# A change to a kernel

A Trainium2 kernel in raw Bass. Each change is traced through the code before it is run; then its result is given, and at the end why.

## The inputs

From the reference program:

~~~python
D_MODEL = 1024
BATCH = 1
SEQ = 512
DEPTH = 1
HEAD_DIM = 64
NSA_HEADS = 8
NSA_KV_HEADS = 2
NSA_GROUP = NSA_HEADS // NSA_KV_HEADS
CMP_BLOCK = 32
CMP_STRIDE = 16
CMP_HIDDEN = 256
SLC_BLOCK = 64
N_SELECT = 16
WINDOW = 512
NSA_Q_BLOCK = 64
N_BRANCH = 3
CONV_CHANNELS = 256
CONV_WIDTH = 31
GLA_HEADS = 4
GLA_KEY_DIM = 128
GLA_VALUE_DIM = 256
GLA_GATE_RANK = 16
GLA_TAU = 16.0
GLA_CHUNK = 64
REL_BUCKETS = 32
REL_MAX_DIST = 128
D_FF = -(-8 * D_MODEL // (3 * 256)) * 256
PLE_DIM = 256
EPS = 1e-6
NEG = -1e30
BIG = 1e30
D_MIX = NSA_HEADS * HEAD_DIM + CONV_CHANNELS + GLA_VALUE_DIM
IN_SPLITS = (
    NSA_HEADS * HEAD_DIM,
    NSA_KV_HEADS * HEAD_DIM, NSA_KV_HEADS * HEAD_DIM,
    NSA_KV_HEADS * HEAD_DIM, NSA_KV_HEADS * HEAD_DIM,
    NSA_KV_HEADS * HEAD_DIM, NSA_KV_HEADS * HEAD_DIM,
    NSA_HEADS * N_BRANCH,
    2 * CONV_CHANNELS,
    GLA_KEY_DIM, GLA_KEY_DIM, GLA_VALUE_DIM,
    GLA_GATE_RANK,
    GLA_VALUE_DIM,
)
D_IN = sum(IN_SPLITS)
def setup_inputs(seed=0):
    out = dict(first_inputs(seed))
    for name, value in second_inputs(seed + 1).items():
        if name != "x":
            out[name + "_2"] = value
    return out
def setup_inputs(seed=0):
    import zlib
    import numpy as np
    out = dict(_drawn_inputs(seed))
    spreads = {}
    factors = {'cmp_pos_k': 24.436,
     'cmp_b1_k': 64.0,
     'cmp_pos_v': 3.146,
     'cmp_b1_v': 8.0,
     'conv_b': 5.1,
     'conv_ln_g': 3.04,
     'conv_ln_b': 8.0,
     'gla_b_alpha': 8.0,
     'gla_norm_g': 3.86,
     'ple_norm_g': 6.85,
     'ctx_2': 3.646,
     'c_ctx_2': 5.158,
     'norm1_g_2': 3.135,
     'norm2_g_2': 15.519,
     'decay_w2_2': 46.031,
     'iclr_a2_2': 7.875,
     'k_k_2': 200.0,
     'k_a_2': 5.39,
     'gn_g_2': 64.0,
     'gn_b_2': 200.0,
     'fourier_g_2': 40.168,
     'ffn_conv_b_2': 38.456}
    for name, (base, spread) in spreads.items():
        noise = np.random.default_rng([zlib.crc32(name.encode()), seed]).standard_normal(out[name].shape)
        drawn = base * np.exp(spread * noise) if base else spread * noise
        out[name] = jnp.asarray(drawn.astype(out[name].dtype))
    for name, factor in factors.items():
        out[name] = (out[name] * factor).astype(out[name].dtype)
    return out
~~~

## The kernel

This version passes the check below. Parts that the changes do not touch are left out, as marked.

~~~python
import math
from contextlib import ExitStack, contextmanager
import numpy as np
import concourse.bass as bass
from concourse import mybir
F32 = mybir.dt.float32
ALU = mybir.AluOpType
ACT = mybir.ActivationFunctionType
AX = mybir.AxisListType
P = 128
D = 1024
KT = D // P
S = 512
CTX = 256
T2 = CTX + S
EPS = 1e-6
NEG = -1e30
NPAIR = 4
# ... lines 19 to 22 left out
C = 64
NCH = S // C
TOEP = 639
STREAM = [("in1", 17), ("ada", 24), ("out1", 8), ("ada6", 4), ("ffn1", 2 * FT), ("pleproj", 2), ("down1", 24),
# ... lines 27 to 44 left out
        self.eng, self.sem, self.total, self.index, self.per = eng, sem, 0, None, 0
    def did(self, ins):
        ins.then_inc(self.sem, 1)
        self.total += 1
    def wait(self, engine=None):
        value = self.total if self.index is None else self.index * self.per + self.total
        (engine or self.eng).wait_ge(self.sem, value)
# ... lines 52 to 55 left out
    def link(self, ins):
        self.did(ins)
        self.wait()
# ... lines 59 to 64 left out
        self.index, self.total = None, start + n * per
class Events:
    def __init__(self, sem, tag, orders, alone=()):
        self.sem_of, self.first, self.given = {}, {}, {}
# ... lines 69 to 77 left out
    def of(self, name):
        if name in self.given:
            g = self.given[name]
            assert self.totals[g[0]] == self.first[name] + g[1] and g[1] < g[2], name
            self.totals[g[0]] += 1
            g[1] += 1
        return self.sem_of[name]
    def __call__(self, name, k):
        return self.sem_of[name], self.first[name] + k
def view(ap, offset, dims):
    return bass.AP(ap.tensor, ap.offset + offset, [list(ap.ap[0])] + [list(d) for d in dims])
def build(nc, A, out, upto=99, dump=None, nunits=NUNITS_PAD):
    with ExitStack() as ctx:
        sem_of = {}
        def sem(name):
            if name not in sem_of:
                sem_of[name] = ctx.enter_context(nc.semaphore(name))
            return sem_of[name]
# ... lines 96 to 98 left out
        ps = [psum[:, b, :] for b in range(8)]
# ... lines 100 to 115 left out
            def remainder(self):
                return Region(self.at, self.end)
# ... lines 118 to 120 left out
        ones = base.take(P)
        ones64 = base.take(P)
        cols = base.take(NCOLS)
        xT = base.take(KT, S)
        hT = base.take(KT, T2)
        sqr = base.take(KT, S)
        mod = base.take(48, 2)
        gains = base.take(3, KT)
        omka = base.take(4)
        rstd = base.take(512)
        rstd2 = base.take(512)
        eps = base.take(1)
        eps_rw = base.take(1)
        def col(name, i=0, n=1):
            return cols[:, COL0[name] + i:COL0[name] + i + n]
# ... lines 136 to 138 left out
        ZCU, ZKS, ZKW, ZKC, ZVC, ZGQ, ZGK, ZGA, ZQ, ZGR = 0, 4, 5, 6, 7, 8, 9, 10, 11, 15
# ... lines 140 to 153 left out
        bias = r_keep.take(8, S)
# ... lines 155 to 169 left out
        low = [r_att.take(2) for _ in range(2)]
# ... lines 171 to 202 left out
        units = A["units"]
        units_done = sem("units_done")
# ... lines 205 to 233 left out
        def arrived(eng, *names):
            for name in names:
                eng.wait_ge(sem("ld_" + name), 16 * LOADS.get(name, 1))
        def per_unit(pe, u0, count, use, body=4):
# ... lines 238 to 249 left out
        def product(pe, slot, rhs, dst, ready=None):
            for k in range(8):
                if ready:
                    ready(pe, k)
                last = pe.matmul(dst, ring[:, slot, k, :], rhs(k), start=(k == 0), stop=(k == 7))
            return last
        def linear_pe(pe, u0, count, rhs, bank_free, banks=4, ready=None):
            def use(slot, j, i):
                pe.wait_ge(bank_free, 4 * i + j + 1)
                return product(pe, slot, rhs, ps[j % banks], ready)
# ... lines 260 to 262 left out
        def norm(src, dst, g, n=S, shift=None, source=None, pooled=True, before_sum=None, after_sum=None,
                 rows=None, late_rows=None, columns=None):
# ... lines 265 to 309 left out
            def dve(eng, steps):
                eng.wait_ge(rooted, r + 1)
                steps.link(eng.reciprocal(rstd[:, 0:n], rstd2[:, 0:n]))
                for k in range(KT):
                    eng.scalar_tensor_tensor(dst(k), src(k), g(k), rstd[:, 0:n], ALU.mult,
                                             ALU.mult).then_inc(scaled, 1)
                if columns:
                    columns(eng, steps)
# ... lines 318 to 338 left out
            def pe(eng, steps):
                arrived(eng, "start")
                for n in range(2):
                    last = eng.matmul(ps[1 + n][0:8, 0:320], relb[0:32, :], onehot[0:32, 320 * n:320 * n + 320],
                                      start=True, stop=True)
                last.then_inc(biased, 1)
# ... lines 345 to 414 left out
            eng.tensor_scalar(rstd, ps[2], 1.0 / 256, EPS, ALU.mult, ALU.add).then_inc(cv.of("varied"), 1)
# ... lines 416 to 470 left out
            def dve(eng, steps):
                conv_taps(eng, steps)
                for t in range(QT):
                    eng.wait_ge(nat, t + 1)
                    nat_ps = ps[4 + 2 * (t % 2)]
                    eng.tensor_copy(vx[:, t, :, 0:64], nat_ps[:, 0:256].rearrange("p (h d) -> p h d", h=4))
                    eng.tensor_copy(gv[:, t, :], nat_ps[:, 256:512]).then_inc(nat_copied, 1)
                conv_scale(eng, steps)
# ... lines 479 to 489 left out
                load(eng, "bias", bias, bias_tiles.rearrange("h p t -> p h t"))
# ... lines 491 to 541 left out
        def attention():
# ... lines 543 to 617 left out
            def dve(eng, steps):
# ... lines 619 to 645 left out
                def combine(i, j):
                    bank, p = out_bank(i, j), pairs.index((i, j))
# ... lines 648 to 719 left out
        def ada_units(eng, n, count):
            def use(slot, j, i):
                b, q = (n + j) // 4, (n + j) % 4
                if q == 0 and b < 11:
                    eng.wait_ge(got, b + 1)
                for k in range(2):
                    last = eng.matmul(ps[ada_bank(b)][0:2, :], cs[:, 2 * q + k:16:8],
                                      ring[:, slot, 4 * k:4 * k + 4, :].rearrange("p a b -> p (a b)"),
                                      start=(q == 0 and k == 0), stop=(q == 3 and k == 1))
                return last
# ... lines 730 to 878 left out
                    eng.tensor_scalar(sqr[:, 4 + hp, :], ps[hp], 1.0 / 64, EPS, ALU.mult, ALU.add).then_inc(e.of("varied"), 1)
# ... lines 880 to 889 left out
                eng.tensor_scalar(omka, col("k_a", 0, 4), -1.0, 1.0, ALU.mult, ALU.add)
            return dict(act=act, pe=pe, dve=dve)
        def residual(tag, rhs, ktiles=8, gate=None, ready=None, primed=False):
            free = sem("residual_free")
            u0, per, r = UNIT0[tag], -(-ktiles // 8), 12 * residuals[0]
            residuals[0] += 1
            def pe(eng, steps):
                def use(slot, j, i):
# ... lines 898 to 907 left out
            def dve(eng, steps):
                if not primed:
                    eng.sem_inc(free, 4)
                with eng.Fori(0, 2) as i:
                    for m in range(4):
                        eng.wait_ge(units_done, u0 + 4 * (per - 1) + m + 1 + 4 * per * i)
                        x = xT[:, 4 * i + m, :]
                        if gate is None:
                            ins = eng.tensor_tensor(x, x, ps[m], ALU.add)
                        else:
                            ins = eng.scalar_tensor_tensor(x, ps[m], gate(4 * i + m), x, ALU.mult, ALU.add)
# ... lines 919 to 936 left out
        def ffn1():
            free_gate, free_up, silued, used = (sem("f1_" + x) for x in ("free_gate", "free_up", "silued", "used"))
            u0 = UNIT0["ffn1"]
            ready = normed()
            def pe(eng, steps):
                def use(slot, j, i):
                    eng.wait_ge((free_gate, free_up)[j % 2], 2 * i + j // 2 + 1)
                    return product(eng, slot, lambda k: hT[:, k, 0:S], ps[j], ready)
                per_unit(eng, u0, 2 * FT, use)
# ... lines 946 to 954 left out
            def dve(eng, steps):
                eng.sem_inc(free_up, 2)
                eng.sem_inc(used, 2)
                with eng.Fori(0, FT // 2) as i:
                    for f in range(2):
                        eng.wait_ge(units_done, u0 + 4 * i + 2 * f + 2)
# ... lines 961 to 963 left out
                        eng.sem_inc(used, 1)
# ... lines 965 to 970 left out
        def ple_project():
            free = sem("pp_free")
            u0 = UNIT0["pleproj"]
            def pe(eng, steps):
                arrived(eng, "pT")
                eng.wait_ge(got, 9)
                def use(slot, j, i):
                    for m in range(4):
                        eng.wait_ge(free, 4 * j + m + 1)
                        for k in range(2):
                            last = eng.matmul(ps[4 + m], ring[:, slot, 2 * m + k, :], pT[:, k, :], start=(k == 0),
                                              stop=(k == 1))
                    return last
                per_unit(eng, u0, 2, use)
            def act(eng, steps):
                load(eng, "pT", pT, A["pT"])
                eng.sem_inc(free, 4)
                for j in range(2):
                    eng.wait_ge(units_done, u0 + j + 1)
                    for m in range(4):
                        eng.copy(pj[:, 4 * j + m, :], ps[4 + m]).then_inc(free, 1)
            return dict(pe=pe, act=act)
        @joined
        def down1():
            used = sem("f1_used")
            def ready(eng, k):
                if k == 0:
                    eng.wait_ge(used, 2 + FT)
# ... lines 999 to 1006 left out
        def ple_gate():
            free, sig, mixed = sem("pg_free"), sem("pg_sig"), sem("pg_mixed")
            u0 = UNIT0["ple"]
            ready = normed()
            def pe(eng, steps):
                linear_pe(eng, u0, 8, lambda k: hT[:, k, 0:S], free, ready=ready)
            def act(eng, steps):
                eng.sem_inc(free, 4)
                with eng.Fori(0, 2) as i:
                    for m in range(4):
                        eng.wait_ge(units_done, u0 + 4 * i + m + 1)
                        eng.wait_ge(mixed, 4 * i + m + 1)
                        eng.activation(gt[:, m, :], ps[m], ACT.Sigmoid).then_inc(sig, 1)
                        eng.wait_ge(sig, 4 * i + m + 1)
                        eng.sem_inc(free, 1)
            def dve(eng, steps):
                eng.sem_inc(mixed, 4)
                with steps.loop(2, 4) as i:
                    for m in range(4):
                        eng.wait_ge(sig, 4 * i + m + 1)
                        steps.link(eng.tensor_tensor(gt[:, m, :], gt[:, m, :], pj[:, 4 * i + m, :], ALU.mult))
                        eng.tensor_tensor(xT[:, 4 * i + m, :], xT[:, 4 * i + m, :], gt[:, m, :], ALU.add)\
                           .then_inc(mixed, 1)
            return dict(pe=pe, act=act, dve=dve)
        @joined
        def norm_final1():
# ... lines 1033 to 1036 left out
            return norm(lambda k: xT[:, k, :], lambda k: xT[:, k, :], lambda k: col("fin_g", k),
                        source=lambda eng, k: eng.wait_ge(sem("pg_mixed"), 4 + k + 1),
                        before_sum=between, rows=rows)
        r4 = base.remainder()
        rC = r4.take(NCH, 4, C)
        kC = r4.take(12, 4, C)
        vC = r4.take(12, 4, C)
        kkC = r4.take(12, 4, C)
# ... lines 1045 to 1073 stand in the diff
            def between(eng):
                for b in (9, 10, 11):
                    ada_units(eng, 4 * b, 4)
# ... lines 1077 to 1083 stand in the diff
                        shift=lambda k: mod[:, k, 0:1], source=lambda eng, k: eng.wait_ge(s, n + k + 1), pooled=False,
                        before_sum=between, after_sum=lambda eng: ada_turn(eng, 6, 11, 4), rows=rows, columns=columns)
        ctx_scaled, ctx_shifted = sem("ctx_scaled"), sem("ctx_shifted")
        @joined
        def norm_ctx():
            def dve(eng, steps):
                for k in range(KT):
                    eng.scalar_tensor_tensor(hT[:, k, 0:CTX], ctxT[:, k, :], gains[:, 1, k:k + 1], rstdc, ALU.mult,
                                             ALU.mult).then_inc(ctx_scaled, 1)
            def act(eng, steps):
                for k in range(KT):
# ... lines 1095 to 1326 stand in the diff
        def stage_take(*dims):
            for r in free_regions:
                if r.at + int(np.prod(dims)) <= r.end:
                    return r.take(*dims)
            raise AssertionError(dims)
        G = 4 * C
        rho = [[Region(yC.offset + (3 * d + n) * G, yC.offset + (3 * d + n + 1) * G).take(4, C) for n in range(3)]
               for d in range(2)]
        kdsum = stage_take(NCH, 4, C)
# ... lines 1336 to 1354 left out
        def rwkv():
# ... lines 1356 to 1380 left out
            def place(at, width=P):
                pair, slot = at
# ... lines 1383 to 1393 left out
            def dst(at, hp, r, lo=0, width=C, per=C):
                pair, slot = at
# ... lines 1396 to 1401 left out
            def pe(eng, steps):
# ... lines 1403 to 1483 left out
                def raw(k, left, it, done):
# ... lines 1485 to 1714 left out
            def pool(eng, steps):
# ... lines 1716 to 1733 left out
                def first(d, it):
# ... lines 1735 to 1739 left out
                    eng.tensor_tensor(Tt, Tt, view(eye, 0, [[0, 4], [1, C]]), ALU.add).then_inc(q["first"], 1)
# ... lines 1741 to 1780 left out
        r9 = Region(kdsum.offset + NCH * 4 * C, hT.offset + KT * T2)
# ... lines 1782 to 1852 left out
        def out2():
            s, n = rw_ready[0]
            def ready(eng, k):
                if k >= 4:
                    eng.wait_ge(s, n + k - 3)
            return residual("out2", lambda k: fT[:, k, :] if k < 4 else rwT[:, k - 4, :], gate=lambda m: mod[:, 16 + m, 0:1],
                            ready=ready, primed=True)
# ... lines 1860 to 1872 left out
        def ffn2():
            free, padded, convolved, silued, conv_used, used = (sem("f2_" + x) for x in (
                "free", "padded", "convolved", "silued", "conv_used", "used"))
            u0 = UNIT0["ffn2"]
            NI = FT // 2
            ready = normed()
            def pe(eng, steps):
                linear_pe(eng, u0, 2 * FT, lambda k: hT[:, k, 0:S], free, ready=ready)
            def act(eng, steps):
# ... lines 1882 to 1888 left out
                def silu(i, f):
                    eng.wait_ge(convolved, 4 * i + 2 * f + 1)
                    eng.wait_ge(used, 2 * i + f + 1)
                    eng.activation(csil[:, f, :], cacc[:, 2 * f].rearrange("p y x -> p (y x)"), ACT.Silu,
                                   bias=fcb[:, bass.ds(2 * i + f, 1)]).then_inc(silued, 1)
# ... lines 1894 to 1901 left out
            def dve(eng, steps):
                def taps(i, f):
                    for j in (2 * f, 2 * f + 1):
                        eng.wait_ge(padded, 4 * i + j + 1)
                    for tap in range(9):
                        for j in (2 * f, 2 * f + 1):
                            w = fcw[:, tap, bass.ds(2 * i + f + FT * (j % 2), 1)]
                            src = pad[:, j, tap // 3:tap // 3 + 8, tap % 3:tap % 3 + 64]
# ... lines 1910 to 1941 left out
        def down2():
            used = sem("f2_used")
            def ready(eng, k):
                if k == 0:
                    eng.wait_ge(sem("f2_free"), 4 + 2 * FT)
                eng.wait_ge(used, 2 + min(k + 1, FT))
# ... lines 1948 to 1966 left out
        def _(eng):
            for j in range(4):
                eng.dma_start(ring[:, j], units[j]).then_inc(landed[j], 16)
            with eng.Fori(1, nunits // 4) as i:
                for j in range(4):
                    eng.wait_ge(units_done, 4 * i + (j - 3))
                    eng.dma_start(ring[:, j], units[4 * i + j]).then_inc(landed[j], 16)
            eng.wait_ge(stage_done, 4 * len(stages))
            for n, (name, dst) in enumerate(dump or []):
                eng.dma_start(dst, named[name]).then_inc(sem("dumped"), 16)
            if out is not None:
                eng.dma_start(out, xT).then_inc(sem("stored"), 16)
# ... lines 1979 to 1985 left out
def _tiles(w):
    k, m = w.shape
    kp, mp = -(-k // D) * D, -(-m // P) * P
    full = np.zeros((kp, mp), np.float32)
    full[:k, :m] = w
    return full.reshape(kp // D, 8, P, mp // P, P).transpose(3, 0, 2, 1, 4).reshape(-1, P, 8, P)
# ... lines 1992 to 1996 left out
def layout(x):
    g = {k: np.asarray(v, np.float32) for k, v in x.items()}
    A = {}
# ... lines 2000 to 2005 left out
    units = {}
    units["in1"] = _tiles(np.concatenate([cu, ks, kw, kc, vc, gq, gk, ga, nq, gr], axis=1))
    wo = g["w_out"][0]
    wo = np.concatenate([wo[64 * h:64 * h + 64] for h in heads] + [wo[512:]], axis=0)
    units["out1"] = _tiles(wo)
    def pairs(a, b):
        return np.stack([_tiles(a), _tiles(b)], axis=1).reshape(-1, P, 8, P)
    units["ffn1"] = pairs(g["ffn_w_gate"][0], g["ffn_w_up"][0])
    units["down1"] = _thirds_last(_tiles(g["ffn_w_down"][0]))
    pp = g["ple_w_proj"][0].reshape(2, P, 2, 4, P).transpose(2, 1, 3, 0, 4).reshape(2, P, 8, P)
    units["pleproj"] = pp
    units["ple"] = _tiles(g["ple_w_gate"][0])
    ada = g["ada_w_2"][0].reshape(4, 2, P, 12, 512).transpose(3, 0, 2, 1, 4).reshape(48, P, 8, P)
    units["ada"] = ada[0:24]
# ... lines 2020 to 2026 stand in the diff
    units = np.concatenate([units[name] for name, _ in STREAM])
    A["units"] = np.concatenate([units, np.zeros((NUNITS_PAD - len(units), P, 8, P), np.float32)])
    assert len(units) == NUNITS
    A["wn"] = np.concatenate([vs, vw, gv, ng], axis=1).reshape(8, P, 536).transpose(1, 0, 2)
    A["xT"] = g["x"][0].T.reshape(8, P, S).transpose(1, 0, 2)
    ident = np.eye(P, dtype=np.float32)
    two = np.kron(np.eye(2), np.ones((64, 64))).astype(np.float32)
    A["consts"] = np.concatenate([ident, np.ones((P, P), np.float32), two], axis=1)
# ... lines 2035 to 2053 left out
    before, upto = s < t, s <= t
# ... lines 2055 to 2079 left out
def kernel(**inputs):
# ... lines 2081 to 2084 left out
    A = {k[3:]: nc.dram_tensor(k, v.shape, F32, kind="ExternalInput").ap() for k, v in arrays.items()}
# ... lines 2086 to 2089 left out
~~~

## The check

Each version is built for the chip and then run in the instruction-level simulator with its race detector on. The run must end, and the outputs must be finite and agree with the reference within bounds. A version can fail by a data race, a semaphore race, a deadlock, NaN or inf, wrong values, a read of memory that it has not written, or a refusal by the build. The simulator fills memory that was never written with NaN and refuses most reads of bytes that still belong to an earlier tile.

## Change 1, to the kernel above

~~~diff
--- before.py
+++ after.py
@@ -1045,29 +1045,29 @@
         yC = r4.take(NCH, 4, C)
         fT = r4.take(4, S)
         gdT = r4.take(S)
-        r5 = r4.remainder()
         RAW = T2 + 3
-        raw = r5.take(12, RAW)
-        dft = r5.take(2, 4, S)
         r6 = r4.remainder()
         sig = [r6.take(12, 4, C) for _ in range(2)]
         kka = [r6.take(12, 4, C) for _ in range(2)]
         kd0 = r6.take(12, 4, C)
         kd = [kd0, kC]
-        r7 = Region(hT.offset, hT.offset + KT * T2)
-        lw = r7.take(T2)
-        la = r7.take(T2)
-        aT = r7.take(2, T2)
-        mixed = Region(r7.end - 4096, r7.end).take(4, 2, S)
-        lowT = sqr[:, 0:3, :].rearrange("p a b -> p (a b)")
-        dft64 = sqr[:, 3, 0:256]
-        r8 = Region(yC.offset, yC.offset + NCH * 4 * C)
-        wl = r8.take(512)
-        al = r8.take(512)
-        r9 = Region(raw.offset, raw.offset + 4 * RAW)
-        kroot = r9.take(2, T2)
-        ksq = r9.take(2, T2)
-        krec = Region(raw.offset + 4 * RAW, raw.offset + 6 * RAW).take(2, T2)
+        r_kka = Region(kka[0].offset, kd0.offset)
+        dft = r_kka.take(2, 4, S)
+        ksq = r_kka.take(2, T2)
+        r_kd = Region(kd0.offset, kd0.offset + 12 * 4 * C)
+        kroot = r_kd.take(2, T2)
+        krec = r_kd.take(2, T2)
+        r_x = Region(xT.offset, xT.offset + KT * S)
+        mixed = r_x.take(4, 2, S)
+        r_x = Region(xT.offset, xT.offset + KT * S)
+        fsq = r_x.take(4, S)
+        scaled_a = r_x.take(T2)
+        r_sqr = Region(sqr.offset, sqr.offset + KT * S)
+        raw = r_sqr.take(3, RAW)
+        dft64 = r_sqr.take(256)
+        wl = r_sqr.take(512)
+        al = r_sqr.take(512)
+        lowT = Region(yC.offset, yC.offset + 2 * T2).take(2, T2)
         @joined
         def norm_x():
             s, n = norms[2]
@@ -1077,7 +1077,7 @@
             def rows(eng):
                 for b in (9, 10, 11):
                     ada_row(eng, b)
-                eng.sem_inc(sem("in2_free"), 4)
+                eng.sem_inc(sem("in2_free"), 2)
             def columns(eng, steps):
                 ada_columns(eng, steps, 2, 24, 48, 4, ((2, 32, 0, "n2_g"),))
             return norm(lambda k: xT[:, k, :], lambda k: hT[:, k, CTX:T2], lambda k: gains[:, 0, k:k + 1],
@@ -1095,232 +1095,284 @@
                     eng.wait_ge(ctx_scaled, k + 1)
                     eng.activation(hT[:, k, 0:CTX], hT[:, k, 0:CTX], ACT.Identity, bias=mod[:, k, 1:2]).then_inc(ctx_shifted, 1)
             return dict(dve=dve, act=act)
-        low_rank_waits = []
         @joined
         def project2():
-            free, free_ctx, tapped = sem("in2_free"), sem("in2_free_ctx"), sem("in2_tapped")
-            scaled_, squared, summed, varied, rooted = (sem("kk_" + x) for x in (
-                "scaled", "squared", "summed", "varied", "rooted"))
+            free, free_ctx, tapped, conv_done = (sem("in2_" + x) for x in ("free", "free_ctx", "tapped", "conv_done"))
+            scaled_, squared, summed, varied, rooted, made_kk = (sem("kk_" + x) for x in (
+                "scaled", "squared", "summed", "varied", "rooted", "made"))
+            low_ready, decayed, decay_kept, rated, rate_kept, rate_used = (sem("lr_" + x) for x in (
+                "ready", "decayed", "decay_kept", "rated", "rate_kept", "rate_used"))
+            first, first_kept, second, second_kept, f_squared, f_summed, f_varied, f_rooted = (sem("fo_" + x) for x in (
+                "first", "first_kept", "second", "second_kept", "squared", "summed", "varied", "rooted"))
             u0 = UNIT0["in2"]
             ready = normed()
-            both = range(4, 14)
-            def dest(m):
-                if m < 12:
-                    return raw[:, m, CTX + 2:CTX + 2 + S], raw[:, m, 1:1 + CTX]
-                if m < 14:
-                    return lowT[:, (m - 12) * T2 + CTX:(m - 11) * T2], lowT[:, (m - 12) * T2:(m - 12) * T2 + CTX]
-                return (gdT, None) if m == 14 else (fT[:, m - 15, :], None)
-            def pieces(m):
+            NP = 19
+            rkv = (4, 5, 6, 7, 8, 9, 10, 11, 0, 1, 2, 3)
+            PLACES = [("low", 0), ("low", 1)] + [("f", n) for n in range(4)] + [("rkv", n) for n in range(8)] + [
+                ("gate", 0)] + [("rkv", n) for n in range(8, 12)]
+            with_ctx = [p for p, (kind, n) in enumerate(PLACES) if kind == "low" or kind == "rkv" and n < 8]
+            place_of = {kn: p for p, kn in enumerate(PLACES)}
+            def after(p, table):
+                return table.get(p, ())
+            DECAYS = {p: (p - 2,) for p in range(2, 10)}
+            FIRSTS = {p: (p - 3,) for p in range(3, 7)}
+            SECONDS = {p: (p - 8,) for p in range(8, 12)}
+            KEYS = {p: (p - 10,) for p in range(10, 14)}
+            RATES = {13: (0,), 14: (1, 2), 15: (3, 4), 16: (5, 6), 17: (7,)}
+            def chunks(ap, n=12):
+                return ap.rearrange("p (c t) -> p c t", c=n)
+            def main_dst(p):
+                kind, n = PLACES[p]
+                if kind == "rkv":
+                    return raw[:, n % 3, CTX + 2:CTX + 2 + S]
+                return lowT[:, n, CTX:T2] if kind == "low" else fT[:, n, :] if kind == "f" else gdT
+            def ctx_dst(p):
+                kind, n = PLACES[p]
+                return raw[:, n % 3, 1:1 + CTX] if kind == "rkv" else lowT[:, n, 0:CTX]
+            def pieces(n):
+                m = rkv[n]
                 q, hp = m // 4, m % 4
-                dst = (rC, kC, vC)[q]
-                lo = 0 if q == 0 else 4
-                out_ = [(dst[:, lo:lo + NCH, hp, :], raw[:, m, CTX + 1:CTX + 1 + S], NCH)]
+                out_ = [((rC, kC, vC)[q][:, (0 if q == 0 else 4):(8 if q == 0 else 12), hp, :],
+                         raw[:, n % 3, CTX + 1:CTX + 1 + S], NCH)]
                 if q:
-                    out_.append((dst[:, 0:4, hp, :], raw[:, m, 0:CTX], 4))
+                    out_.append(((rC, kC, vC)[q][:, 0:4, hp, :], raw[:, n % 3, 0:CTX], 4))
                 return out_
+            def n_pieces(n):
+                return 2 * min(n, 8) + max(n - 8, 0)
+            def pair(b):
+                return ps[b], ps[b + 1][:, 0:256]
+            def rate_bank(n):
+                return 6 if n % 2 == 0 else 4
             def pe(eng, steps):
-                def use(m):
+                def unit(p):
                     def f(slot, j, i):
-                        eng.wait_ge(free, m + 1)
-                        last = product(eng, slot, lambda k: hT[:, k, CTX:T2], ps[m % 4], ready)
-                        if m in both:
-                            eng.wait_ge(free_ctx, m - 3)
-                            last = product(eng, slot, lambda k: hT[:, k, 0:CTX], ps[4 + m % 4][:, 0:CTX],
+                        eng.wait_ge(free, p + 1)
+                        last = product(eng, slot, lambda k: hT[:, k, CTX:T2], ps[p % 2], ready)
+                        if p in with_ctx:
+                            c = with_ctx.index(p)
+                            eng.wait_ge(free_ctx, c + 1)
+                            last = product(eng, slot, lambda k: hT[:, k, 0:CTX], ps[2 + c % 2][:, 0:CTX],
                                            lambda eng, k: eng.wait_ge(ctx_shifted, k + 1))
                         return last
-                    return f
-                def key_sums(hp):
+                    per_unit(eng, u0 + p, 1, f)
+                def low_rank(bank, w, src, done):
+                    a, b = pair(bank)
+                    eng.matmul(a, w, src[:, 0:512], start=True, stop=True)
+                    eng.matmul(b, w, src[:, 512:T2], start=True, stop=True).then_inc(done, 1)
+                def decay(n):
+                    d, hp = n // 4, n % 4
+                    r = slice(64 * d, 64 * d + 64)
+                    if n == 0:
+                        arrived(eng, "low_rank")
+                        eng.wait_ge(low_ready, 1)
+                    else:
+                        eng.wait_ge(decay_kept, n)
+                    low_rank(4, wl[r, hp * P:(hp + 1) * P], lowT[r, 0], decayed)
+                def rate(n):
+                    d, hp = n // 4, n % 4
+                    r = slice(64 * d, 64 * d + 64)
+                    if n == 0:
+                        eng.wait_ge(f_varied, 1)
+                    elif n == 1:
+                        eng.wait_ge(varied, 4)
+                    else:
+                        eng.wait_ge(rate_kept, n - 1)
+                    low_rank(rate_bank(n), al[r, hp * P:(hp + 1) * P], lowT[r, 1], rated)
+                def dft_first(ct):
+                    eng.wait_ge(free, 2 + place_of["f", ct] + 1)
+                    if ct == 0:
+                        arrived(eng, "fourier")
+                    else:
+                        eng.wait_ge(first_kept, 2 * ct)
+                    for tt in range(4):
+                        last = eng.matmul(ps[6 + tt // 2][:, 256 * (tt % 2):256 * (tt % 2) + 256],
+                                          fT[:, ct, tt * P:(tt + 1) * P], dft64, start=True, stop=True)
+                        if tt % 2:
+                            last.then_inc(first, 1)
+                def dft_second(ct):
+                    eng.wait_ge(first_kept, 8)
+                    if ct >= 2:
+                        eng.wait_ge(second_kept, ct - 1)
+                    for tt in range(4):
+                        for q in range(2):
+                            last = eng.matmul(ps[6 + ct % 2], mixed[:, tt, q, ct * P:(ct + 1) * P], dft[:, q, tt, :],
+                                              start=(tt + q == 0), stop=(tt == 3 and q == 1))
+                    last.then_inc(second, 1)
+                def dft_sum():
+                    eng.wait_ge(f_squared, 4)
+                    for ct in range(4):
+                        last = eng.matmul(ps[6], ones, fsq[:, ct, :], start=(ct == 0), stop=(ct == 3))
+                    last.then_inc(f_summed, 1)
+                def key_sum(hp):
                     eng.wait_ge(squared, hp + 1)
-                    if hp >= 2:
-                        eng.wait_ge(varied, hp - 1)
-                    b = 4 + 2 * (hp % 2)
-                    eng.matmul(ps[b], ones64, ksq[:, hp % 2, 0:512], start=True, stop=True)
-                    eng.matmul(ps[b + 1][:, 0:256], ones64, ksq[:, hp % 2, 512:T2], start=True, stop=True).then_inc(summed, 1)
-                for m in range(19):
-                    per_unit(eng, u0 + m, 1, use(m))
-                    if m in (15, 17):
-                        eng.wait_ge(free_ctx, 14)
-                        for hp in (m - 15, m - 14):
-                            key_sums(hp)
+                    if hp == 0:
+                        eng.wait_ge(decay_kept, 8)
+                    else:
+                        eng.wait_ge(varied, hp)
+                    a, b = pair(4)
+                    eng.matmul(a, ones64, ksq[:, hp % 2, 0:512], start=True, stop=True)
+                    eng.matmul(b, ones64, ksq[:, hp % 2, 512:T2], start=True, stop=True).then_inc(summed, 1)
+                for p in range(NP):
+                    unit(p)
+                    for ct in after(p, FIRSTS):
+                        dft_first(ct)
+                    for ct in after(p, SECONDS):
+                        dft_second(ct)
+                    for n in after(p, DECAYS):
+                        decay(n)
+                    if p == 12:
+                        dft_sum()
+                    for hp in after(p, KEYS):
+                        key_sum(hp)
+                    for n in after(p, RATES):
+                        rate(n)
             def act(eng, steps):
-                taps = [0]
-                def first_taps(m):
-                    eng.wait_ge(free, m + 5)
-                    eng.wait_ge(free_ctx, max(m - 3, 0) + 4)
-                    for dst, src, n in pieces(m):
-                        eng.activation(dst, view(src, 0, [[C, n], [1, C]]), ACT.Copy, scale=col("rconv", m)).then_inc(tapped, 1)
+                def keep_main(p):
+                    kind, n = PLACES[p]
+                    eng.wait_ge(units_done, u0 + p + 1)
+                    if kind == "rkv" and n >= 3:
+                        eng.wait_ge(conv_done, n - 2)
+                    eng.copy(main_dst(p), ps[p % 2]).then_inc(free, 1)
+                def first_taps(n):
+                    eng.wait_ge(free, 2 + place_of["rkv", n] + 1)
+                    if n < 8:
+                        eng.wait_ge(free_ctx, 2 + with_ctx.index(place_of["rkv", n]) + 1)
+                    for dst, src_, c in pieces(n):
+                        eng.activation(dst, view(src_, 0, [[C, c], [1, C]]), ACT.Copy, scale=col("rconv", rkv[n])).then_inc(tapped, 1)
+                def keep_first(ct):
+                    for half in range(2):
+                        eng.wait_ge(first, 2 * ct + half + 1)
+                        eng.copy(mixed[:, 2 * half:2 * half + 2, :, ct * P:(ct + 1) * P],
+                                 ps[6 + half].rearrange("p (t q c) -> p t q c", t=2, q=2)).then_inc(first_kept, 1)
+                def keep_second(ct):
+                    eng.wait_ge(second, ct + 1)
+                    eng.copy(fT[:, ct, :], ps[6 + ct % 2]).then_inc(second_kept, 1)
+                def keep_decay(n):
+                    d, hp = n // 4, n % 4
+                    a, b = pair(4)
+                    eng.wait_ge(decayed, n + 1)
+                    bias_ = col("w0", n)
+                    eng.activation(sig[d][:, 0:8, hp, :], chunks(a, 8), ACT.Sigmoid, bias=bias_)
+                    eng.activation(sig[d][:, 8:12, hp, :], chunks(b, 4), ACT.Sigmoid, bias=bias_).then_inc(decay_kept, 1)
+                def keep_rate(n):
+                    d, hp = n // 4, n % 4
+                    a, b = pair(rate_bank(n))
+                    eng.wait_ge(rated, n + 1)
+                    if n == 0:
+                        eng.wait_ge(summed, 4)
+                    bias_ = col("a0", n)
+                    eng.activation(kka[d][:, 0:8, hp, :], chunks(a, 8), ACT.Sigmoid, bias=bias_)
+                    eng.activation(kka[d][:, 8:12, hp, :], chunks(b, 4), ACT.Sigmoid, bias=bias_).then_inc(rate_kept, 1)
                 def key_squares(hp):
                     eng.wait_ge(scaled_, hp + 1)
                     if hp >= 2:
                         eng.wait_ge(summed, hp - 1)
-                        eng.wait_ge(varied, hp + 1 - 2)
-                    eng.activation(ksq[:, hp % 2, :].rearrange("p (c t) -> p c t", c=12), kkC[:, :, hp, :], ACT.Square)\
-                       .then_inc(squared, 1)
+                    eng.activation(chunks(ksq[:, hp % 2, :]), kkC[:, :, hp, :], ACT.Square).then_inc(squared, 1)
                 def key_roots(hp):
                     eng.wait_ge(varied, hp + 1)
                     eng.activation(kroot[:, hp % 2, :], kroot[:, hp % 2, :], ACT.Sqrt).then_inc(rooted, 1)
-                for m in range(19):
-                    eng.wait_ge(units_done, u0 + m + 1)
-                    eng.copy(dest(m)[0], ps[m % 4]).then_inc(free, 1)
-                    if m == 0:
+                for p in range(NP):
+                    keep_main(p)
+                    if p == 0:
                         eng.wait_ge(ctx_shifted, 8)
                         load(eng, "x_out", x_dram, xT.rearrange("p a b -> p (a b)"))
                         load(eng, "fourier", dft, A["dft"])
                         load(eng, "fourier", dft64, A["dft64"])
                         load(eng, "low_rank", wl[:, :], A["w_low"])
                         load(eng, "low_rank", al[:, :], A["a_low"])
-                    if 1 <= m <= 12:
-                        first_taps(m - 1)
-                    if m == 14:
-                        key_squares(0)
-                        key_squares(1)
-                    if m == 16:
-                        key_roots(0)
-                        key_roots(1)
-                        key_squares(2)
-                        key_squares(3)
-                key_roots(2)
-                key_roots(3)
+                    if p == 1:
+                        eng.wait_ge(free, 4)
+                        eng.wait_ge(free_ctx, 4)
+                        eng.activation(lowT[:, 0], lowT[:, 0], ACT.Tanh).then_inc(low_ready, 1)
+                    if p == 3:
+                        arrived(eng, "x_out")
+                    kind, n = PLACES[p - 1]
+                    if p and kind == "rkv":
+                        first_taps(n)
+                    for ct in after(p, FIRSTS):
+                        keep_first(ct)
+                    for ct in after(p, SECONDS):
+                        keep_second(ct)
+                    for n in after(p, DECAYS):
+                        keep_decay(n)
+                    if 9 <= p <= 12:
+                        key_squares(p - 9)
+                    if p == 11:
+                        eng.wait_ge(second_kept, 4)
+                        for ct in range(4):
+                            eng.activation(fsq[:, ct, :], fT[:, ct, :], ACT.Square).then_inc(f_squared, 1)
+                    if p == 13:
+                        eng.wait_ge(f_varied, 1)
+                        eng.activation(rstd2, rstd, ACT.Sqrt).then_inc(f_rooted, 1)
+                    if 11 <= p <= 14:
+                        key_roots(p - 11)
+                    for n in after(p, RATES):
+                        keep_rate(n)
+                first_taps(11)
             def dve(eng, steps):
+                def taps(n):
+                    for i, (dst, src_, c) in enumerate(pieces(n)):
+                        eng.wait_ge(tapped, n_pieces(n) + i + 1)
+                        for tap in (1, 2):
+                            steps.link(eng.scalar_tensor_tensor(dst, view(src_, tap, [[C, c], [1, C]]),
+                                                                col("rconv", 12 * tap + rkv[n]), dst, ALU.mult, ALU.add))
+                    eng.sem_inc(conv_done, 1)
+                def key_scale(hp):
+                    eng.tensor_scalar(kkC[:, :, hp, :], kC[:, :, hp, :], col("k_k", hp), None, ALU.mult).then_inc(scaled_, 1)
+                def key_var(hp):
+                    a, b = pair(4)
+                    eng.wait_ge(summed, hp + 1)
+                    if hp >= 2:
+                        eng.wait_ge(made_kk, hp - 1)
+                    eng.tensor_scalar(kroot[:, hp % 2, 0:512], a, 1e-12, None, ALU.add)
+                    eng.tensor_scalar(kroot[:, hp % 2, 512:T2], b, 1e-12, None, ALU.add).then_inc(varied, 1)
+                def key_norm(hp):
+                    eng.wait_ge(rooted, hp + 1)
+                    eng.wait_ge(scaled_, 4)
+                    steps.link(eng.reciprocal(krec[:, hp % 2, :], kroot[:, hp % 2, :]))
+                    eng.tensor_tensor(kkC[:, :, hp, :], kkC[:, :, hp, :], chunks(krec[:, hp % 2, :]), ALU.mult)\
+                       .then_inc(made_kk, 1)
+                def rates(n):
+                    d, hp = n // 4, n % 4
+                    a = kka[d][:, :, hp, :]
+                    eng.wait_ge(rate_kept, n + 1)
+                    eng.wait_ge(made_kk, 4)
+                    steps.link(eng.tensor_scalar(chunks(scaled_a), a, col("k_a", hp), omka[:, hp:hp + 1], ALU.mult, ALU.add))
+                    steps.link(eng.tensor_tensor(kd[d][:, :, hp, :], kC[:, :, hp, :], chunks(scaled_a), ALU.mult))
+                    steps.link(eng.tensor_tensor(a, kkC[:, :, hp, :], a, ALU.mult))
                 for at in (0, CTX + 1, RAW - 1):
                     steps.did(eng.memset(raw[:, :, at:at + 1], 0.0))
                 steps.wait()
-                eng.sem_inc(free_ctx, 4)
-                n_ = 0
-                for m in range(14):
-                    if m in both:
-                        eng.wait_ge(units_done, u0 + m + 1)
-                        eng.tensor_copy(dest(m)[1], ps[4 + m % 4][:, 0:CTX]).then_inc(free_ctx, 1)
-                    for dst, src, n in pieces(m - 1) if 1 <= m <= 12 else ():
-                        n_ += 1
-                        eng.wait_ge(tapped, n_)
-                        for tap in (1, 2):
-                            steps.link(eng.scalar_tensor_tensor(dst, view(src, tap, [[C, n], [1, C]]),
-                                                                col("rconv", 12 * tap + m - 1), dst, ALU.mult, ALU.add))
-                for hp in range(4):
-                    eng.tensor_scalar(kkC[:, :, hp, :], kC[:, :, hp, :], col("k_k", hp), None, ALU.mult).then_inc(scaled_, 1)
-                eng.wait_ge(scaled_, 4)
-                for hp0 in (0, 2):
-                    for hp in (hp0, hp0 + 1):
-                        b = 4 + 2 * (hp % 2)
-                        eng.wait_ge(summed, hp + 1)
-                        if hp >= 2:
-                            steps.wait()
-                        eng.tensor_scalar(kroot[:, hp % 2, 0:512], ps[b], 1e-12, None, ALU.add)
-                        eng.tensor_scalar(kroot[:, hp % 2, 512:T2], ps[b + 1][:, 0:256], 1e-12, None, ALU.add).then_inc(varied, 1)
-                    for hp in (hp0, hp0 + 1):
-                        eng.wait_ge(rooted, hp + 1)
-                        steps.link(eng.reciprocal(krec[:, hp % 2, :], kroot[:, hp % 2, :]))
-                        steps.did(eng.tensor_tensor(kkC[:, :, hp, :], kkC[:, :, hp, :],
-                                                    krec[:, hp % 2, :].rearrange("p (c t) -> p c t", c=12), ALU.mult))
-                steps.wait()
+                eng.sem_inc(free_ctx, 2)
+                for p in range(NP):
+                    kind, n = PLACES[p]
+                    if p in with_ctx:
+                        eng.wait_ge(units_done, u0 + p + 1)
+                        eng.tensor_copy(ctx_dst(p), ps[2 + with_ctx.index(p) % 2][:, 0:CTX]).then_inc(free_ctx, 1)
+                    kind, n = PLACES[p - 1]
+                    if p and kind == "rkv":
+                        taps(n)
+                        if n < 4:
+                            key_scale(n)
+                    if 11 <= p <= 14:
+                        key_var(p - 11)
+                    if p == 13:
+                        eng.wait_ge(f_summed, 1)
+                        eng.tensor_scalar(rstd, ps[6], 1.0 / 512, EPS, ALU.mult, ALU.add).then_inc(f_varied, 1)
+                    if 12 <= p <= 15:
+                        key_norm(p - 12)
+                    if p == 14:
+                        eng.wait_ge(f_rooted, 1)
+                        steps.link(eng.reciprocal(rstd, rstd2))
+                        for ct in range(4):
+                            eng.wait_ge(f_squared, 4)
+                            eng.scalar_tensor_tensor(fT[:, ct, :], fT[:, ct, :], col("fo_g", ct), rstd, ALU.mult, ALU.mult)
+                    for n in after(p - 1, RATES):
+                        rates(n)
+                taps(11)
+                for n in after(NP - 1, RATES):
+                    rates(n)
             return dict(pe=pe, act=act, dve=dve)
-        @joined
-        def fourier():
-            e = Events(sem, "fourier", {
-                "act": (("firsts", 16), ("squared", 4), ("rooted", 1),),
-                "pe": (("first", 16), ("second", 4), ("summed", 1),),
-                "dve": (("varied", 1), ("out", 4)),
-            })
-            projected = sem("in2_free")
-            def act(eng, steps):
-                eng.wait_ge(*e("first", 1))
-                eng.activation(lw, lowT[:, 0:T2], ACT.Tanh)
-                eng.copy(la, lowT[:, T2:2 * T2]).then_inc(sem("low_moved"), 1)
-                for n in range(16):
-                    ct, tt = n // 4, n % 4
-                    eng.wait_ge(*e("first", n + 1))
-                    for q in range(2):
-                        last = eng.copy(mixed[:, tt, q, ct * P:(ct + 1) * P], ps[n % 4][:, q * P:(q + 1) * P])
-                    last.then_inc(e.of("firsts"), 1)
-                for ct in range(4):
-                    eng.wait_ge(*e("second", ct + 1))
-                    eng.activation(sqr[:, 4 + ct, :], ps[4 + ct], ACT.Square).then_inc(e.of("squared"), 1)
-                eng.wait_ge(*e("varied", 1))
-                eng.activation(rstd2, rstd, ACT.Sqrt).then_inc(e.of("rooted"), 1)
-            def pe(eng, steps):
-                arrived(eng, "fourier")
-                eng.wait_ge(projected, 23)
-                for n in range(16):
-                    ct, tt = n // 4, n % 4
-                    if n >= 4:
-                        eng.wait_ge(*e("firsts", n - 3))
-                    eng.matmul(ps[n % 4][:, 0:256], fT[:, ct, tt * P:(tt + 1) * P], dft64, start=True, stop=True)\
-                       .then_inc(e.of("first"), 1)
-                eng.wait_ge(*e("firsts", 16))
-                eng.wait_ge(sem("kk_varied"), 4)
-                for ct in range(4):
-                    for tt in range(4):
-                        for q in range(2):
-                            last = eng.matmul(ps[4 + ct], mixed[:, tt, q, ct * P:(ct + 1) * P], dft[:, q, tt, :],
-                                              start=(tt + q == 0), stop=(tt == 3 and q == 1))
-                    last.then_inc(e.of("second"), 1)
-                for ct in range(4):
-                    eng.wait_ge(*e("squared", ct + 1))
-                    last = eng.matmul(ps[0], ones, sqr[:, 4 + ct, :], start=(ct == 0), stop=(ct == 3))
-                last.then_inc(e.of("summed"), 1)
-            def dve(eng, steps):
-                eng.wait_ge(*e("summed", 1))
-                eng.tensor_scalar(rstd, ps[0], 1.0 / 512, EPS, ALU.mult, ALU.add).then_inc(e.of("varied"), 1)
-                eng.wait_ge(*e("rooted", 1))
-                steps.link(eng.reciprocal(rstd, rstd2))
-                for ct in range(4):
-                    eng.scalar_tensor_tensor(fT[:, ct, :], ps[4 + ct], col("fo_g", ct), rstd, ALU.mult, ALU.mult)\
-                       .then_inc(e.of("out"), 1)
-            low_rank_waits.append((e("varied", 1), e("out", 4)))
-            return dict(act=act, pe=pe, dve=dve)
-        @joined
-        def low_rank():
-            made, read, rated, used = (sem("lr_" + x) for x in ("made", "read", "rated", "used"))
-            def pe(eng, steps):
-                arrived(eng, "low_rank")
-                eng.wait_ge(sem("low_moved"), 1)
-                varied, written = low_rank_waits[0]
-                eng.wait_ge(*varied)
-                n = 0
-                for d in range(2):
-                    r = slice(64 * d, 64 * d + 64)
-                    for hp in range(4):
-                        for wgt, src in ((wl, lw), (al, la)):
-                            b = 2 * (n % 4)
-                            if n >= 4:
-                                eng.wait_ge(read, n - 3)
-                            elif n == 2:
-                                eng.wait_ge(*written)
-                            w = wgt[r, hp * P:(hp + 1) * P]
-                            eng.matmul(ps[b], w, src[r, 0:512], start=True, stop=True)
-                            eng.matmul(ps[b + 1][:, 0:256], w, src[r, 512:T2], start=True, stop=True).then_inc(made, 1)
-                            n += 1
-            def act(eng, steps):
-                n = 0
-                for d in range(2):
-                    for hp in range(4):
-                        b = 2 * (n % 4)
-                        eng.wait_ge(made, n + 1)
-                        bias = col("w0", 4 * d + hp)
-                        eng.activation(sig[d][:, 0:8, hp, :], ps[b].rearrange("p (c t) -> p c t", c=8), ACT.Sigmoid, bias=bias)
-                        eng.activation(sig[d][:, 8:12, hp, :], ps[b + 1][:, 0:256].rearrange("p (c t) -> p c t", c=4),
-                                       ACT.Sigmoid, bias=bias).then_inc(read, 1)
-                        n += 1
-                        b = 2 * (n % 4)
-                        eng.wait_ge(made, n + 1)
-                        k = 4 * d + hp
-                        if k >= 2:
-                            eng.wait_ge(used, k - 1)
-                        bias = col("a0", k)
-                        eng.activation(aT[:, k % 2, 0:512], ps[b], ACT.Sigmoid, bias=bias).then_inc(rated, 1)
-                        eng.activation(aT[:, k % 2, 512:T2], ps[b + 1][:, 0:256], ACT.Sigmoid, bias=bias).then_inc(read, 1)
-                        n += 1
-            def dve(eng, steps):
-                for d in range(2):
-                    for hp in range(4):
-                        k = 4 * d + hp
-                        eng.wait_ge(read, 2 * k + 2)
-                        a = aT[:, k % 2, :].rearrange("p (c t) -> p c t", c=12)
-                        steps.link(eng.tensor_tensor(kka[d][:, :, hp, :], kkC[:, :, hp, :], a, ALU.mult))
-                        steps.link(eng.tensor_scalar(a, a, col("k_a", hp), omka[:, hp:hp + 1], ALU.mult, ALU.add))
-                        eng.tensor_tensor(kd[d][:, :, hp, :], kC[:, :, hp, :], a, ALU.mult).then_inc(used, 1)
-            return dict(act=act, pe=pe, dve=dve)
         free_regions = [Region(hT.offset, hT.offset + KT * T2), Region(sqr.offset, sqr.offset + KT * S),
                         Region(xT.offset, xT.offset + KT * S),
                         Region(r6.at, SB_COLS)]
@@ -2020,7 +2072,7 @@
     for b in range(6, 12):
         units[f"ada{b}"] = ada[4 * b:4 * b + 4]
     w2 = g["w_in_2"][0]
-    units["in2"] = _tiles(np.concatenate([w2[:, 512:], w2[:, :512]], axis=1))
+    units["in2"] = _tiles(np.concatenate([w2[:, 2048:2304], w2[:, :512], w2[:, 1024:2048], w2[:, 2304:], w2[:, 512:1024]], axis=1))
     units["out2"] = _tiles(g["w_out_2"][0])
     units["ffn2"] = pairs(g["ffn_w_up_2"][0][:, :2816], g["ffn_w_up_2"][0][:, 2816:])
     units["down2"] = _thirds_last(_tiles(g["ffn_w_down_2"][0]))
~~~

### Trace

**Step 1. The diff, hunk by hunk.**
- Buffers: `raw` shrinks from 12 slots to 3 and moves into `sqr`, with `dft64`, `wl`, `al`. `dft` and `ksq` go into `kka`; `kroot` and `krec` into `kd0`. `mixed`, then `fsq` and `scaled_a`, go over `xT`. `lowT` goes into `yC`. `lw`, `la` and `aT` vanish.
- `norm_x.rows`: `in2_free` is primed with 2 instead of 4.
- `project2`: one stage of 19 places absorbs `fourier` and `low_rank`. Main banks are 0-1, context 2-3, decay and key sums 4-5, Fourier 6-7, and rates alternate between 6-7 and 4-5. New semaphores are `conv_done`, `kk_made`, several `lr_` and `fo_` ones.
- `fourier` and `low_rank` are removed.
- `layout`: the columns of `in2` are reordered.

**Step 2. Do the overlays fit?** `sqr` has 4096 columns; raw 3·771 = 2313, plus 256, 512 and 512, gives 3593. The two `kka` tiles have 6144; `dft` 4096 plus `ksq` 1536 gives 5632. `kd0` has 3072, and `kroot` plus `krec` take exactly 3072. `mixed` takes all 4096 of `xT`; `fsq` plus `scaled_a` take 2816. `lowT` takes 1536 of the 2048 in `yC`. All fit.

**Step 3. Does the weight order match `PLACES`?** New columns: 2048:2304 are two low units, :512 four Fourier units, 1024:2048 eight units for old m = 4..11, 2304: the gate, 512:1024 old m = 0..3. That matches places 0-1, 2-5, 6-13, 14 and 15-18, with `rkv = (4..11, 0..3)`.

**Step 4. Main and context handshakes.** `unit(p)` waits `free >= p + 1`. With priming 2 this means places up to p-2 are copied, which is right for two banks. `with_ctx` is 0, 1, 6..13. At p = 6, c = 2, the wait is `free_ctx >= 3`, met by priming 2 plus one copy, and bank 2 was the one copied. At p = 13, c = 9, it is 10, met by the DVE copy of place 11. These rings turn.

**Step 5. Is a `raw` slot overwritten early?** `keep_main` for n >= 3 waits `conv_done >= n - 2`, so taps(n-3) have ended; they in turn waited for `tapped`. The DVE context copy of n = 3 at p = 9 follows taps(0) at p = 7 on the same engine, each closed by `steps.link`. The zero columns 0, 257 and 770 lie outside the copied ranges 1..256 and 258..769, so they survive reuse.

**Step 6. Is `xT` saved before `mixed` replaces it?** ACT issues the `x_out` load at p = 0 and runs `arrived(eng, "x_out")` at p = 3, ahead of `keep_first(0)` at the same p. `fsq` overwrites `mixed` only after `second_kept >= 4`, which follows `second` 4, the last PE read.

**Step 7. Fourier and decay progress.** `dft_first(0)` at p = 3 waits `free >= 5`, given by ACT after place 2. `dft_second(0)` at p = 8 waits `first_kept >= 8`, complete at ACT p = 6. `decay(0)` at p = 2 waits `low_ready`, produced at ACT p = 1 after `free >= 4` and `free_ctx >= 4`, both met by places 0 and 1. `keep_decay(7)` comes at p = 9, so `key_sum(0)` at PE p = 10 finds banks 4-5 free through `decay_kept >= 8`.

**Step 8. The key chain by hand.** `key_scale(0..3)` run on DVE at p = 7..10. ACT squares hp 0..3 at p = 9..12. PE sums at p = 10..13. DVE runs `key_var(p - 11)` at 11..14; ACT roots at 11..14. At p = 11, ACT reaches `key_squares(2)`, which needs `summed >= 1` from PE p = 10: present. `key_roots(0)` then needs `varied` 1 from DVE p = 11, which needs only `tapped` from ACT's earlier `first_taps(4)`. At p = 12, `key_norm(0)` needs `rooted` 1 and `scaled_` 4, both available. At p = 13, `key_var(2)` waits `made_kk >= 1`, given at p = 12. No cycle so far.

**Step 9. Can rates start where they are placed?** PE `rate(0)` at p = 13 waits `f_varied`, set by DVE at p = 13 after `f_summed` from PE p = 12. ACT `keep_rate(0)` waits `rated >= 1` and `summed >= 4`; `key_sum(3)` precedes `rate(0)` in PE p = 13 and its `varied >= 3` comes from DVE `key_var(2)`. So `rate_kept` reaches 1. `kka` is then free of `dft` and `ksq` readers.

On DVE the loop ends each trip with `for n in after(p - 1, RATES): rates(n)`. At p = 14, `after(13, RATES)` is `(0,)`, so `rates(0)` is issued in trip 14. It begins with `eng.wait_ge(rate_kept, n + 1)` and then `eng.wait_ge(made_kk, 4)`.

Who raises `made_kk`? Only `key_norm`, through `.then_inc(made_kk, 1)`, under `if 12 <= p <= 15: key_norm(p - 12)`. Trip 12 gives 1, trip 13 gives 2, trip 14 gives 3. The fourth, `key_norm(3)`, belongs to trip 15, behind this wait on the same DVE stream. The semaphore is `kk_made`, a new name; the printed `lr_` and `fo_` sets do not touch it, and no priming `sem_inc` on it is printed.

**Step 10. Is the rest of trip 14 reachable, so the wait is really met?** DVE trip 14: place 14 is not in `with_ctx`; taps(7) get `tapped` from ACT p = 14 after `keep_main(14)`; `key_var(3)` has `summed` 4 and `made_kk` 2; `key_norm(2)` has `rooted` 3 from ACT p = 13; `f_rooted` is set at ACT p = 13. DVE therefore arrives at `made_kk >= 4` holding 3 and stops. ACT goes on until `keep_main(17)`, where n = 10 needs `conv_done >= 8`. DVE did increment it to 8 with taps(7), so that passes; place 18 needs 9, from taps(8) in DVE trip 16, never issued. The later `stage_done` wait is never met either.

**Step 11. Anything met sooner?** `lowT` tanh in place waits for both copies. Bank 6 passes from `keep_second(2)` to `dft_sum` through `second_kept` 4 and `f_squared` 4. `rate(1)` reuses banks 4-5 after `varied >= 4`. `kd0` over `kroot` and `krec` is guarded by the same `made_kk >= 4`. No earlier race appears in the printed lines; where `ctxT` lies and the banks of `ada_columns` are left out.

**Step 12. Forecast.** The wait of `rates(0)` for four norms, placed one trip before the fourth on its own in-order stream, holds on every schedule. No earlier fault was found in what is printed, so the run should stop in a deadlock in `project2`, trip p = 14 of DVE.

Verdict before the run: it deadlocks (chance of passing: 3 in 100).

### Result

The version deadlocked.

~~~text
DeadlockException: Deadlock detected!
simulate(): machine quiescent with 11 timeline(s) still parked — deadlock:
  Core 0: DVE waits for an instruction of its own.
  The program has branches, so an instruction said to be still to come may never run.
  Core 0: DVE is stuck at I-8647 (TensorScalarPtr, kernel.py:1340): kk_made (Sem171) is 3 and must be >= 4. DVE I-8657 (TensorTensor, kernel.py:1333) would add 1, but comes 5 instructions after this wait, on the same engine.
  Core 0: PL is stuck at I-12105 (EventSemaphore, just before kernel.py:1776): stage_done (Sem105) is 18 and must be >= 20. ACT I-11216 (Drain, just before kernel.py:232) would add 1, but comes 3 instructions after I-11211, where ACT is stuck; 9 more instructions would add to it.
  Core 0: SP is stuck at I-12660 (FusedRegOps, just before kernel.py:2025): units_done (Sem100) is 170 and must be >= 171. PE I-7178 (Matmult, kernel.py:904) would add 1, but comes 4312 instructions after I-2444, where PE is stuck; 19 more instructi
~~~

## Trying a fix

Step 9 found this fault: kk_made is 3 and must be >= 4 in rates(0), and the add named as I-8657 is key_norm(3), later on DVE. Reading RATES one place later on DVE, at p - 2 and NP - 2, puts all four norms first and keeps all eight rates.

~~~diff
--- before.py
+++ after.py
@@ -1368,8 +1368,8 @@
                             eng.wait_ge(f_squared, 4)
                             eng.scalar_tensor_tensor(fT[:, ct, :], fT[:, ct, :], col("fo_g", ct), rstd, ALU.mult, ALU.mult)
-                    for n in after(p - 1, RATES):
+                    for n in after(p - 2, RATES):
                         rates(n)
                 taps(11)
-                for n in after(NP - 1, RATES):
+                for n in after(NP - 2, RATES):
                     rates(n)
             return dict(pe=pe, act=act, dve=dve)
~~~

rates(0) moves to DVE trip 15, after key_norm(3), whose root ACT gives in trip 14. Rates 1 to 6 follow in trips 16 to 18 and rate 7 after the loop, so none is lost. PE and ACT wait on no result of rates, and conv_done still arrives in order. The remaining risk is a race in the overlays, in lines that are left out, which the deadlock may have hidden; the printed guards look complete. Chance of passing: 80 in 100.

The patched version passed the check.

The run confirms that with the DVE rates read one place later every stage ends and the outputs agree; the patched version was not run on a chip. This cures the fault: `rates(0)` now follows `key_norm(3)` in trip 15. It also moves `rates(1)` to `rates(7)` one place later, though their waits would have been met at the old places once `rates(0)` had moved. The check found no fault in the overlays past trip 14.

## Why change 1 failed

The rule that decides the case: a wait may not precede, on one in-order stream, an increment that it needs and that nothing else gives. The Trainium skill's "PSUM — Partial Sum Buffer" page calls the VectorE queue strict FIFO, so a chip would hang too (not run). Before the change, `low_rank` was a `@joined` part of its own, written after `project2`, whose DVE stream ended with all four norms and `steps.wait()`.

The trace in hindsight. The forecast was right, and by the real cause; step 9 decided it.

Step 8 is false in one clause: DVE p = 11 "needs only `tapped`". The code there also waits `units_done >= u0 + 12`, and `key_var(0)` waits `summed >= 1`. Both are met by PE places 11 and 10, so the conclusion stands.

The failing run confirms that DVE gets as far as trip 14. It does not itself test the overlays of step 2 past that point, but the patched version keeps them and passed. Step 11 left `ctxT` and the banks of `ada_columns` open, since their lines are left out.

To carry over. When separate stages are merged into one software-pipelined loop, for each wait list which trip of the same engine's stream issues the increments it asks for, and check that the last of them comes before the wait, not one trip later.
